# A change to a kernel

A Trainium2 kernel in raw Bass. Each change is traced through the code before it is run; then its result is given, and at the end why.

## The inputs

From the reference program:

~~~python
D_MODEL = 1024
BATCH = 1
SEQ = 256
DEPTH = 2
N_A_LAYERS = DEPTH // 2
N_B_LAYERS = DEPTH - N_A_LAYERS
EPS = 1e-6
PLE_DIM = 256
D_FF = ((8 * D_MODEL // 3 + 255) // 256) * 256
A_KEY_DIM = 128
A_HEADS = D_MODEL // A_KEY_DIM
A_VAL_DIM = D_MODEL // A_HEADS
A_WIDTH = A_HEADS * A_KEY_DIM
A_CHUNK = 64
B_HEADS = 16
B_NOPE = 128
B_ROPE = 64
B_VDIM = 128
B_Q_LORA = 512
B_KV_LORA = 256
Q_BLOCK = 128
ROPE_THETA = 10000.0
HEAD_DIM = 64
MOBA_HEADS = D_MODEL // (2 * HEAD_DIM)
NSA_HEADS = D_MODEL // (2 * HEAD_DIM)
NSA_KV_GROUPS = 2
NSA_HPG = NSA_HEADS // NSA_KV_GROUPS
MOBA_BLOCK = 256
MOBA_TOPK = 3
CMP_LEN = 32
CMP_STRIDE = 16
SLC_BLOCK = 64
SLC_TOPN = 16
WINDOW = 512
Q_CHUNK = 128
RMS_EPS = 1e-6
NEG = -1e9
FORCE_BONUS = 1e4
MOBA_W = MOBA_HEADS * HEAD_DIM
NSA_W = NSA_HEADS * HEAD_DIM
KV_W = NSA_KV_GROUPS * HEAD_DIM
SPLITS = [MOBA_W] * 4 + [NSA_W] + [KV_W] * 6 + [3 * NSA_HEADS] + [NSA_W]
D_IN = sum(SPLITS)
_drawn_inputs = setup_inputs
def setup_inputs(seed=0):
    out = dict(first_inputs(seed))
    for name, value in second_inputs(seed + 1).items():
        if name != "x":
            out[name + "_2"] = value
    return out
def setup_inputs(seed=0):
    import zlib
    import numpy as np
    out = dict(_drawn_inputs(seed))
    spreads = {}
    factors = {'a_out_gain': 4.461,
     'kv_norm_in': 8.0,
     'kv_latent_norm': 8.0,
     'b_q_norm': 8.0,
     'b_ada_2': 2.849,
     'pe_k_2': 8.0}
    for name, (base, spread) in spreads.items():
        noise = np.random.default_rng([zlib.crc32(name.encode()), seed]).standard_normal(out[name].shape)
        drawn = base * np.exp(spread * noise) if base else spread * noise
        out[name] = __import__('jax').numpy.asarray(drawn.astype(out[name].dtype))
    for name, factor in factors.items():
        out[name] = (out[name] * factor).astype(out[name].dtype)
    return out
~~~

## The kernel

This version passes the check below. Parts that the changes do not touch are left out, as marked.

~~~python
import numpy as np
import concourse.bass as bass
from concourse import mybir
F32 = mybir.dt.float32
F32R = mybir.dt.float32r
BF16 = mybir.dt.bfloat16
I32 = mybir.dt.int32
U32 = mybir.dt.uint32
ACT = mybir.ActivationFunctionType
ALU = mybir.AluOpType
AX = mybir.AxisListType
P = 128
T = 256
TB = T // P
D = 1024
KD = D // P
# ... lines 17 to 22 left out
HC = CH // 2
NRAW = 2
NSLOT = 4
AHEAD = NSLOT - 1
# ... lines 27 to 32 left out
NOPE, ROPE, VDIM = 128, 64, 128
SCALE_B = float((NOPE + ROPE) ** -0.5)
HEADS_C = 8
DH = 64
GROUPS = 2
# ... lines 38 to 44 stand in the diff
C_N = C_LVL + P // 2 * len(LEVELS)
def shape_constants():
    c = np.zeros((P, C_N), np.float32)
    p = np.arange(P)
    c[:, C_IDENT:C_IDENT + P] = np.eye(P)
# ... lines 50 to 57 left out
    for b in range(TB):
        d = (b * P + p)[:, None] - (np.arange(CMP_T) * 16 + 31)[None, :]
        c[:, C_CMPD + b * CMP_T:C_CMPD + (b + 1) * CMP_T] = np.maximum(d, 0)
        c[:, C_CMPM + b * CMP_T:C_CMPM + (b + 1) * CMP_T] = np.where(d >= 0, 0.0, NEG)
# ... lines 62 to 66 left out
    for n, L in enumerate(LEVELS):
# ... lines 68 to 72 left out
        self.at, self.count, self.last = at, {}, None
    def __call__(self, sem, name=None, by=1):
        n = self.count.get(sem.name, 0) + by
        self.count[sem.name] = n
        self.last = (sem, n)
# ... lines 78 to 82 left out
        self.last = (sem, self.count[sem.name])
def chunk_table():
    first, n = {}, 0
    sizes = []
    for f, after in ((0, [("hgrn", 16), ("aout", 4)]), (1, [("ple0", 5), ("kvd", 2)]),
                     (2, [("dq", 2), ("kvup", 4), ("uq", 8), ("bout", 8)]), (3, [("ple1", 5)])):
        sizes += [(f"in{f}", 2 * PAIRS), (f"out{f}", PAIRS)] + after
    for l in range(2):
        sizes += [(f"win{l}", 16), (f"wout{l}", 4)]
    for name, size in sizes:
        first[name] = n
        n += size
    return first, n
def build(nc, io, known):
    at = {}
    first, n_chunks = chunk_table()
    used = {first["kvd"] + 1: (HC, 0)}
    parts = {first["kvd"] + 1: (2, 0)}
# ... lines 101 to 108 stand in the diff
        landings.append([(landings[c - NRAW][h] if c >= NRAW else 0) + parts.get(c, (1, 1))[h] for h in range(2)])
    names = ["x_landed", "ident_landed", "const_landed", "gains_landed", "others_landed", "ple_landed", "cmp_landed", "out_landed", "landed00", "landed01", "landed10", "landed11",
             "hi_ready", "lo_ready", "pe_groups", "act_steps", "dve_steps", "pool_steps",
             "gate_scaled", "up_scaled", "silu_ready", "hidden_ready", "hidden_hi", "hidden_lo", "mod_landed0", "mod_landed1", "mod_steps"]
    sem = {n: nc.alloc_semaphore(n) for n in names}
    landed = [[sem[f"landed{r}{h}"] for h in range(2)] for r in range(NRAW)]
    hi_ready, lo_ready, pe_groups = sem["hi_ready"], sem["lo_ready"], sem["pe_groups"]
    act_steps, dve_steps, pool_steps = sem["act_steps"], sem["dve_steps"], sem["pool_steps"]
    gate_scaled, up_scaled, silu_ready = sem["gate_scaled"], sem["up_scaled"], sem["silu_ready"]
    hidden_ready, hidden_hi, hidden_lo = sem["hidden_ready"], sem["hidden_hi"], sem["hidden_lo"]
    def when(name):
        s, n = known[name] if known else ("pe_groups", 1)
        return sem[s], n
# ... lines 122 to 151 left out
    small = fixed("small", [P, 64])
    rst = fixed("rst", [P, TB])
# ... lines 154 to 252 left out
    ksz = place("ksz", [P, GROUPS, 2, T])
    kwz = place("kwz", [P, GROUPS, 2, T])
    y_at = posn[0]
    vmz = place("vmz", [P, TB, HEADS_C, P])
    vsz = place("vsz", [P, TB, GROUPS, 2, P])
    vwz = place("vwz", [P, TB, GROUPS, 2, P])
    zm = place("zm", [P, 4, T])
    zn = place("zn", [P, 4, T])
    kcz = place("kcz", [P, GROUPS, 2, 16])
    vcz = place("vcz", [16, GROUPS, 2, P])
    gates = place("gates", [P, TB, 24])
    cbias = place("cbias", [P, HEADS_C, TB, CMP_T], BF16)
    gh = place("gh", [DH, 64])
    gx = place("gx", [DH, 64])
    wc2 = place("wc2", [DH, 3, DH])
    temp_at = posn[0]
    kA = place("kA", [P, 4, T])
    win = place("win", [P, 2, 16, 2 * CMP_T])
    wc1 = place("wc1", [P, 2, 16, DH])
# ... lines 272 to 279 left out
    kc2 = place("kc2", [P, 2, GROUPS, T])
# ... lines 281 to 285 left out
    gates_f = place("gates_f", [24, T])
    place, _ = at_offset(region)
    otok = place("otok", [P, TB, D])
    bank = [nc.alloc_psum_tensor(f"bank{i}", [P, 512], F32) for i in range(8)]
    ident = const[:, C_IDENT:C_IDENT + P]
# ... lines 291 to 308 left out
    def two(ap):
        return ap.rearrange("p (a n) -> p a n", a=2)
    def f32(ap):
        return ap.bitcast(F32)
    def half_columns(c, h):
        return slice(HC * h, HC * h + (used[c][h] or 8)) if c in used else slice(HC * h, HC * (h + 1))
    def slot(w, c, k):
        rows, cols = k
# ... lines 317 to 323 stand in the diff
    block_ctx = nc.Block()
    block = block_ctx.__enter__()
    @block.sync
    def _(sp):
# ... lines 328 to 330 left out
        def load(c, k, src):
            r, n = k
            if c in used:
                half_free(c, 1)
                dst = w_raw[:, c % NRAW, 0:r * n].rearrange("p (k n) -> p k n", k=r)
                sp.dma_start(dst, src.rearrange("(k p) n -> p k n", p=P)).then_inc(landed[c % NRAW][0], 16)
                return
            for h in range(2):
                load_half(c, h, r, src[r // 2 * P * h:r // 2 * P * (h + 1), :])
        def load_half(c, h, r, src, i2=0):
            half_free(c, h, i2)
            sp.dma_start(w_raw[:, c % NRAW, HC * h:HC * (h + 1)].rearrange("p (k n) -> p k n", k=r // 2),
                         src.rearrange("(k p) n -> p k n", p=P)).then_inc(landed[c % NRAW][h], 16)
# ... lines 344 to 393 left out
        for u in range(8):
            c = first["uq"] + u
            half_free(c, 1)
            for at_, width in ((0, NOPE), (NOPE, ROPE)):
                for h in range(2):
                    src = io["b_w_uq"][0][:, (2 * u + h) * (NOPE + ROPE) + at_:(2 * u + h) * (NOPE + ROPE) + at_ + width]
                    col = 2 * at_ + h * width
                    sp.dma_start(w_raw[:, c % NRAW, 0:4 * 384].rearrange("p (k n) -> p k n", k=4)[:, :, col:col + width],
                                 src.rearrange("(k p) n -> p k n", p=P)).then_inc(landed[c % NRAW][0], 16)
# ... lines 403 to 425 left out
    def _(pool):
        did = Steps(at)
# ... lines 428 to 453 left out
        def reduce_angles():
# ... lines 455 to 457 left out
            src = ang
            for part in (part1, part2, part3):
# ... lines 460 to 462 left out
                G.tensor_tensor(red[:, :], mag[:, :], src[:, :], ALU.add).then_inc(*did(pool_steps))
                src = red
# ... lines 465 to 531 left out
        for l in range(2):
            pool.wait_ge(*when(("x", 9 + l, 3)))
            for z in (kmz, vmz, ksz, kwz, vsz, vwz, kcz, vcz):
                last = nc.gpsimd.memset(z[tuple(slice(None) for _ in z.shape)], 0.0).then_inc(*did(pool_steps))
            nc.gpsimd.memset(small[:, 32:33], 0.0).then_inc(*did(pool_steps, ("zeros", l)))
            for kv, name in enumerate(("ck", "cv")):
                pool.dma_start(wc1[:, kv, :, :], io[f"w_{name}1_2"][l].rearrange("(r p) e -> p r e", p=P)).then_inc(sem["cmp_landed"], 16)
                for n in ((0, 1), (2,))[kv]:
                    pool.dma_start(wc2[:, n, :], io[f"w_{name}2_2"][l]).then_inc(sem["cmp_landed"], 16)
# ... lines 541 to 544 left out
    def _(act):
        did = Steps(at)
        A = nc.scalar.activation
# ... lines 548 to 550 left out
        def load_others():
            for dst, src in others:
                act.dma_start(dst, src).then_inc(sem["others_landed"], 16)
# ... lines 554 to 559 left out
        def hi(c, it=None, halves=(0, 1)):
            if c >= n_chunks:
                return
            i2 = 0 if it is None else 32 * it
            i4 = 0 if it is None else 4 * it
            for h in halves:
                act.wait_ge(landed[c % NRAW][h], 16 * landings[c][h] + i2)
                if c >= NSLOT and h == 0:
                    act.wait_ge(pe_groups, when(("chunk", c - NSLOT))[1] + i4)
                cols = half_columns(c, h)
                A(w_hi[:, c % NSLOT, cols], w_raw[:, c % NRAW, cols], ACT.Copy).then_inc(*did(hi_ready))
        def high(nu, v, gain, m, xh=xh):
            act.wait_ge(*when(("x", v, m)))
            for k in (2 * m, 2 * m + 1):
                A(xh[:, k, :], X[:, k, :], ACT.Copy, scale=gain(k)).then_inc(*did(act_steps, ("xh", nu, k)))
# ... lines 575 to 595 left out
        def ffn(f, nu, v, gain, s, free, late=(), aside=None, before_out=None, summed=False):
# ... lines 597 to 599 left out
            def pair(c, p, it=None):
# ... lines 601 to 609 left out
                A(hh[:, k, :], hid_t[:, p % 2, :, :], ACT.Copy).then_inc(*did(hidden_hi))
            def first_pair():
# ... lines 612 to 619 left out
                A(hh[:, 0:2, :], hid_t[:, 0, :, :], ACT.Copy).then_inc(*did(hidden_hi))
# ... lines 621 to 642 left out
        def aside():
            act.wait_ge(*when("lb_shift"))
            A(small[:, 16:32], small[:, 0:16], ACT.Exp).then_inc(*did(act_steps, "lb_exp"))
# ... lines 646 to 649 left out
        c0 = first["hgrn"]
# ... lines 651 to 691 left out
        for m in range(4):
# ... lines 693 to 696 left out
            A(hg_oh[:, 2 * m:2 * m + 2, :], hg_b[:, 2 * m:2 * m + 2, :], ACT.Copy).then_inc(*did(act_steps, ("oh", m)))
        for j in range(3):
            hi(first["aout"] + j + AHEAD)
        def embedding(l, q):
            if q == 1:
                act.wait_ge(*when(("pt", l)))
                A(pth[:, :, :], pt[:, :, :], ACT.Copy).then_inc(*did(act_steps, ("pth", l)))
# ... lines 704 to 741 left out
        def latent_split(q):
# ... lines 743 to 745 left out
            else:
                act.wait_ge(*when("ckn"))
                A(ckh[:, :, :], ck[:, :, :], ACT.Copy).then_inc(*did(act_steps, "ckh"))
        ffn(2, 6, 4, g_norm(1, 0), 4, ("chunk", first["kvd"] - 1), (), latent_squares, latent_split, True)
        norm(7, 5, g_norm(1, 1), 5, ("chunk", first["out2"] - 1), [first["dq"] - 1 + AHEAD])
        c0 = first["dq"]
# ... lines 752 to 758 left out
        for u in range(4):
            hi(first["kvup"] + u + AHEAD)
            for b in range(TB):
                act.wait_ge(*when(("v", u, b)))
                A(vb[:, b, 512 * u:512 * u + 512], bank[4 * (u % 2) + 2 + b][:, :], ACT.Copy).then_inc(*did(act_steps, ("vb", u, b)))
# ... lines 764 to 766 left out
            if u == 1:
                for j in range(4):
                    act.wait_ge(*when(("cqn", j)))
                    A(cqh[:, j, :], cq[:, j, :], ACT.Copy).then_inc(*did(act_steps, ("cqh", j)))
        for u in range(8 - AHEAD):
            hi(first["uq"] + u + AHEAD)
        def exps(item, b0, s, nm, den, width=None):
# ... lines 774 to 777 left out
            for h in range(2):
                for t in range(TB):
                    n = (t + 1) * P
                    if width is None:
                        src, cols = bank[b0 + t][:, h * n:(h + 1) * n], slice(t * P, t * P + n)
                    else:
                        src, cols = bank[b0][:, (2 * t + h) * width:(2 * t + h + 1) * width], slice(16 * t, 16 * t + width)
                    A(s[:, h, cols], src, ACT.Exp, bias=nm[:, 2 * t + h:2 * t + h + 1],
                      accum_out=den[:, 2 * t + h:2 * t + h + 1]).then_inc(*did(act_steps, ("exps", item)))
        def probs_t(item, buf, width):
            act.wait_ge(*when(("pt", item)))
            for h in range(2):
                A(buf[:, h, 0:width], bank[4 + h][:, 0:width], ACT.Copy).then_inc(*did(act_steps, ("ptcopy", item)))
        for i in range(8):
# ... lines 792 to 794 left out
            if i >= 2:
                act.wait_ge(*when(("ob", i - 2)))
                A(oh[:, 2 * (i - 2):2 * (i - 2) + 2, :], two(bank[6 + i % 2][:, :]), ACT.Copy).then_inc(*did(act_steps, ("oh", "b", i - 2)))
            hi(first["bout"] + i // 2, None, [i % 2])
        probs_t(("b", 7), ptB[:, 1], 3 * P)
        for i in (6, 7):
            act.wait_ge(*when(("ob", i)))
            A(oh[:, 2 * i:2 * i + 2, :], two(bank[6 + i % 2][:, :]), ACT.Copy).then_inc(*did(act_steps, ("oh", "b", i)))
        for j in range(1, 7):
            hi(first["bout"] + j + AHEAD)
# ... lines 805 to 816 left out
        for l in range(2):
            nu, v, s = 10 + 2 * l, 9 + l, 9 + 2 * l
            if l:
                squares(v, s)
                hi(first["win1"] + 1)
            for k in range(KD):
                act.wait_ge(*when(("xn", l, k)))
                A(xh[:, k, :], sq[:, k, :], ACT.Identity, bias=mods[:, l, k:k + 1]).then_inc(*did(act_steps, ("xh", nu, k)))
            c0 = first[f"win{l}"]
# ... lines 826 to 836 stand in the diff
                    A(z[:, 2 * j:2 * j + 2, :], two(bank[n % 8][:, :]), ACT.Silu).then_inc(*did(act_steps, ("z", l, n)))
# ... lines 838 to 845 stand in the diff
            def y_hi(i):
                kind, m, start, stop = ITEMS[i]
                if stop:
                    k = m if kind == "moba" else 4 + m
                    act.wait_ge(*when(("y", l, k)))
# ... lines 851 to 858 stand in the diff
                    y_hi(i - 3)
            tail(len(ITEMS) - 1)
            for i in range(len(ITEMS) - 3, len(ITEMS)):
                y_hi(i)
            s += 1
            for j in range(4):
                act.wait_ge(*when(("wout", l, j)))
                A(sq[:, 2 * j:2 * j + 2, :], two(bank[j][:, :]), ACT.Square).then_inc(*did(act_steps, ("sq", s, j)))
            root(s)
            hi(first[f"wout{l}"] + 4)
        for m in range(4):
            act.wait_ge(*when(("xout", m)))
            A(otok[:, :, T * m:T * m + T], two(bank[m][:, :]), ACT.Copy).then_inc(*did(act_steps, ("otok", m)))
    @block.tensor
    def _(pe):
        did = Steps(at)
        mm = nc.tensor.matmul
        release = {}
        def take(b):
            if b in release:
                pe.wait_ge(*when(release[b]))
        def keep_clock(n):
            take(7)
            for _ in range(n):
                mm(bank[7][:, 0:T], ones[:, :], const[:, 0:T], start=True, stop=True)
        def three(out, lhs, rhs, start, stop, skip=False):
            mm(out, lhs[1], rhs[0], start=start, stop=False, skip_group_check=skip)
            mm(out, lhs[0], rhs[1], start=False, stop=False, skip_group_check=skip)
            return mm(out, lhs[0], rhs[0], start=False, stop=stop, skip_group_check=skip)
# ... lines 888 to 890 left out
        def sums(s):
# ... lines 892 to 894 left out
            for k in range(tiles):
                pe.wait_ge(*when(("folded", s) if s in FOLDED else ("sq", s, k // 2)))
                last = mm(bank[b][:, 0:T], ones[:, :], sq[:, k, :], start=(k == 0), stop=(k == tiles - 1))
            last.then_inc(*did(pe_groups, ("sums", s)))
            release[b] = ("std", s)
        def sums_pair(s, m, sq=sq):
# ... lines 901 to 904 left out
            for k in (2 * m, 2 * m + 1):
                last = mm(bank[b][:, 0:T], ones[:, :], sq[:, k, :], start=(k == 0), stop=(k == KD - 1))
# ... lines 907 to 1028 left out
        nc.tensor.transpose(bank[4][:, 0:103], vrow0[0:103, :], ident[0:103, 0:103]).then_inc(*did(pe_groups, ("cols", 0)))
        release[4] = ("col", 0)
        pe.wait_ge(*when("memsets"))
        def aside():
            pe.wait_ge(sem["others_landed"], 16 * 3)
            for n, (rows_, cnt) in ((1, (vrow1, 88)), (2, (vrow2, 64))):
                nc.tensor.transpose(bank[4 + n][:, 0:cnt], rows_[0:cnt, :], ident[0:cnt, 0:cnt]).then_inc(*did(pe_groups, ("cols", n)))
                release[4 + n] = ("col", n)
        def positions():
            take(7)
            pe.wait_ge(*when("pos_f"))
            mm(bank[7][:, 0:T], ones[0:1, :], turns[0:1, :], start=True, stop=True).then_inc(*did(pe_groups, "pos"))
            release[7] = "ang0"
        ffn(0, 0, 0, aside)
        c0 = first["hgrn"]
        for j in range(4):
            columns(c0 + j, 4 + j, xs, xwait(1) if j == 0 else None, ("pf", j))
# ... lines 1046 to 1056 left out
        release[3] = "rst_copy"
# ... lines 1058 to 1110 left out
        for m in range(4):
            take(m)
            pe.wait_ge(*when(("osq", m)))
            mm(bank[m][:, :], ones[:, :], sq[:, 2 * m:2 * m + 2, :].rearrange("p a n -> p (a n)"), start=True, stop=True).then_inc(*did(pe_groups, ("osum", m)))
            release[m] = ("oln", m)
        columns(c0 + 15, 0, xs, None, ("pg", 3))
        release[0] = ("g", 3)
# ... lines 1118 to 1154 left out
        release[4] = "ck"
# ... lines 1156 to 1161 left out
        release[5] = "kr"
        sums(4)
        def latent_sums():
# ... lines 1165 to 1172 left out
            mm(bank[3][:, 0:T], const[:, C_PERM:C_PERM + P], kr[:, :], start=True, stop=True).then_inc(*did(pe_groups, "krswap"))
# ... lines 1174 to 1210 left out
        def swap(u):
# ... lines 1212 to 1214 left out
            mm(bank[b][:, 0:T], const[:, C_PERM:C_PERM + P], qraw[:, u % 2, :], start=True, stop=True).then_inc(*did(pe_groups, ("qswap", u)))
# ... lines 1216 to 1263 left out
        def values_b(i):
# ... lines 1265 to 1267 left out
            for h in range(2):
# ... lines 1269 to 1271 left out
                mm(o[:, P:T], v[0], ptB[:, i % 2, h, P:T], start=True, stop=False)
                last = mm(o[:, P:T], v[1], ptB[:, i % 2, h, T:T + P], start=False, stop=True)
            last.then_inc(*did(pe_groups, ("ob", i)))
            release[b] = ("ol", "b", i)
        c0 = first["bout"]
        def bout(q):
# ... lines 1278 to 1280 left out
            pe.wait_ge(lo_ready, 2 * (c0 + q + 1))
            pe.wait_ge(*when(("ol", "b", q)))
            w = split(c0 + q, (2, D))
# ... lines 1284 to 1289 left out
            if q < 7:
                last.then_inc(*did(pe_groups, ("chunk", c0 + q)))
# ... lines 1292 to 1305 left out
        at[("chunk", c0 + 7)] = at[("bout", 3)]
# ... lines 1307 to 1314 left out
            sums_pair(9, m, sq_f)
        release[sums_bank(9)] = "mean_f"
        for l in range(2):
            nu, v, s = 10 + 2 * l, 9 + l, 9 + 2 * l
# ... lines 1319 to 1325 stand in the diff
                    columns(c, b, xs, xwait(nu) if n == 0 else None, key)
                    release[b] = ("z", l, n) if name[0] == "z" else ("proj", l, n)
                elif name in ("vm", "vsvw"):
                    tokens(c, b, xs, key, slice(0, 256))
                    release[b] = ("proj", l, n)
                elif name == "gl":
# ... lines 1332 to 1334 left out
                    for k in range(KD):
                        last = three(bank[b][0:24, 0:T], [a[:, k, :] for a in w], [a[:, k, :] for a in xs], k == 0, k == KD - 1)
                    last.then_inc(*did(pe_groups, key))
                    at[("chunk", c)] = at[key]
                    release[b] = ("gates_f", l)
# ... lines 1340 to 1383 stand in the diff
                        last = mm(bank[b0][:, t * 2 * CMP_T:(t + 1) * 2 * CMP_T], q[:, m, t * P:(t + 1) * P], kcz[:, g, :, 0:CMP_T], start=True, stop=False)
                        last = mm(bank[b0][:, t * 2 * CMP_T:(t + 1) * 2 * CMP_T], ident_bf[:, :], cbias[:, 2 * m:2 * m + 2, t, :], start=False, stop=True)
                    last.then_inc(*did(pe_groups, ("s", ("c", l, i), 1)))
                    release[b0] = ("exps", ("c", l, i))
                    return
                kz = {"moba": kmz[:, m], "slc": ksz[:, g], "win": kwz[:, g]}[kind]
                for t in range(TB):
                    b, n = b0 + t, (t + 1) * P
                    take(b)
                    mm(bank[b][:, 0:2 * n], q[:, m, t * P:(t + 1) * P], kz[:, :, 0:n], start=True, stop=False)
                    mm(bank[b][:, 0:2 * n], ident_bf[:, :], bias[:, 2 * m:2 * m + 2, T - n:T], start=False, stop=True).then_inc(*did(pe_groups, ("s", ("c", l, i), t)))
                    release[b] = ("exps", ("c", l, i))
            def transposes_c(i):
                if ITEMS[i][0] != "cmp":
# ... lines 1398 to 1401 left out
                for h in range(2):
                    for t in range(TB):
                        last = nc.tensor.transpose(bank[4 + h][0:16, t * P:(t + 1) * P], sC[:, i % 3, h, 16 * t:16 * t + 16], ident)
                    release[4 + h] = ("ptcopy", ("c", l, i))
                last.then_inc(*did(pe_groups, ("pt", ("c", l, i))))
            def values_c(i):
                kind, m, start, stop = ITEMS[i]
                g = m // 2
                k = m if kind == "moba" else 4 + m
                b = 6 + k % 2
# ... lines 1412 to 1417 stand in the diff
                        last = mm(o, vcz[0:CMP_T, g, h, :], ptC[0:CMP_T, i % 2, h, 0:T], start=False, stop=(h == 1), skip_group_check=True)
                        continue
                    v = {"moba": [vmz[:, t, 2 * m + h, :] for t in range(TB)],
                         "slc": [vsz[:, t, g, h, :] for t in range(TB)], "win": [vwz[:, t, g, h, :] for t in range(TB)]}[kind]
                    block0 = lambda: mm(o, v[0], ptC[:, i % 2, h, 0:T], start=(start and h == 0), stop=(stop and h == 1), skip_group_check=True)
                    block1 = lambda: mm(o[:, P:T], v[1], ptC[:, i % 2, h, T:T + P], start=False, stop=False, skip_group_check=True)
# ... lines 1424 to 1428 left out
            def wout(k):
                pe.wait_ge(*when(("yl", l, k)))
                for j in range(4):
                    c = first[f"wout{l}"] + j
# ... lines 1433 to 1436 left out
                    for i in range(2):
                        last = three(bank[j][:, i * T:(i + 1) * T], [a[:, k, i * P:(i + 1) * P] for a in w],
                                     [a[:, k, :] for a in xs], k == 0 and i == 0, k == KD - 1, True)
                    if k == KD - 1:
# ... lines 1441 to 1447 stand in the diff
                if i + 2 < n_items:
                    scores_c(i + 2)
                if i == n_items - 1:
                    wout(0)
                if i >= 1:
                    values_c(i - 1)
                if i == n_items - 1:
                    wout(1)
                transposes_c(i)
            wout(2)
            wout(3)
            values_c(n_items - 1)
            for k in range(4, KD):
                wout(k)
# ... lines 1462 to 1464 left out
        for m in range(4):
            take(m)
            pe.wait_ge(*when(("x", 11, m)))
            for t in range(TB):
                for k in (2 * m, 2 * m + 1):
                    last = nc.tensor.transpose(bank[m][:, t * T + k % 2 * P:t * T + k % 2 * P + P], X[:, k, t * P:(t + 1) * P], ident)
            last.then_inc(*did(pe_groups, ("xout", m)))
    @block.vector
    def _(dve):
        did = Steps(at)
        V = nc.vector
        def lo(c, it=None, halves=(0, 1)):
            if c >= n_chunks:
                return
            for h in halves:
                dve.wait_ge(hi_ready, 2 * c + h + 1 + (0 if it is None else 8 * it))
                cols = half_columns(c, h)
                V.tensor_tensor(w_lo[:, c % NSLOT, cols], w_raw[:, c % NRAW, cols], f32(w_hi[:, c % NSLOT, cols]), ALU.subtract).then_inc(*did(lo_ready))
# ... lines 1483 to 1509 left out
        def modulate(f, k, part, it=None):
# ... lines 1511 to 1594 left out
        V.memset(small[:, 50:51], 0.0).then_inc(*did(gate_scaled))
        V.memset(small[:, 51:52], 0.0).then_inc(*did(up_scaled))
        dve.wait_ge(*when(("cols", 0)))
        V.tensor_copy(col0[:, 0:103], bank[4][:, 0:103]).then_inc(*did(dve_steps, ("col", 0)))
        def aside():
            dve.wait_ge(sem["others_landed"], 16 * 3)
            V.tensor_copy(turns[0:1, :], pos_i[0:1, :]).then_inc(*did(dve_steps, "pos_f"))
            V.tensor_copy(ident_bf[:, :], ident).then_inc(*did(dve_steps))
# ... lines 1603 to 1605 left out
            V.tensor_max(small[:, 32:40], col0[:, 64:72], col0[:, 72:80]).then_inc(*did(dve_steps))
            dve.wait_ge(*did.last)
            V.tensor_tensor(two(small[:, 0:16]), two(col0[:, 64:80]), rep(small[:, 32:40], 2), ALU.subtract).then_inc(*did(dve_steps, "lb_shift"))
            dve.wait_ge(*when("lb_exp"))
            V.tensor_tensor(small[:, 32:40], small[:, 16:24], small[:, 24:32], ALU.add).then_inc(*did(dve_steps))
            dve.wait_ge(*did.last)
            V.reciprocal(small[:, 40:48], small[:, 32:40]).then_inc(*did(dve_steps))
            dve.wait_ge(*did.last)
            V.tensor_tensor(lb[:, :], small[:, 16:24], small[:, 40:48], ALU.mult).then_inc(*did(dve_steps))
# ... lines 1615 to 1620 left out
        c0 = first["hgrn"]
# ... lines 1622 to 1658 left out
        for m in range(4):
            dve.wait_ge(*when(("diag", m)))
            V.tensor_tensor(diag_view(m), bank[m][:, :].rearrange("p (h t n) -> p h t n", h=2, t=2),
                            rep(rep(ident, 2), 2), ALU.mult).then_inc(*did(dve_steps, ("diag_in", m)))
        factors(0)
        def merge(n, only=None):
# ... lines 1665 to 1775 left out
        def latent_split(q):
# ... lines 1777 to 1788 left out
            for h in range(2):
                rows_ = slice(h * ROPE, (h + 1) * ROPE)
                V.tensor_tensor(krz[rows_, h, :], kr_t[rows_, 0, :], kr_t[rows_, 1, :], ALU.add).then_inc(*did(dve_steps))
# ... lines 1792 to 1870 left out
        for j in range(1, 7):
            lo(first["bout"] + j + AHEAD)
# ... lines 1873 to 1885 left out
        for l in range(2):
# ... lines 1887 to 1904 left out
            if l:
                lo(first["win1"] + 1)
                lo(first["win1"] + 2)
# ... lines 1908 to 1911 left out
            for h in range(HEADS_C):
                V.scalar_tensor_tensor(bias[:, h, :], const[:, C_DIST:C_DIST + T], -slope(h), const[:, C_DMASK:C_DMASK + T], ALU.mult, ALU.add).then_inc(*did(dve_steps))
                V.scalar_tensor_tensor(cbias[:, h, :, :].rearrange("p a n -> p (a n)"), const[:, C_CMPD:C_CMPD + 2 * CMP_T], -slope(h),
                                       const[:, C_CMPM:C_CMPM + 2 * CMP_T], ALU.mult, ALU.add).then_inc(*did(dve_steps))
            c0 = first[f"win{l}"]
            def zero_padded(dst, src, key):
# ... lines 1918 to 1926 stand in the diff
                if name in ("qm", "qn"):
                    dve.wait_ge(*when(key))
                    q = qm if name == "qm" else qs
                    V.tensor_scalar(q[:, 2 * j:2 * j + 2, :], src, float(DH ** -0.5), None, ALU.mult).then_inc(*did(dve_steps, done))
                elif name == "km":
                    dve.wait_ge(*when(key))
                    zero_padded(kmz[:, 2 * j:2 * j + 2, :, :], src, done)
                elif name == "vm":
                    dve.wait_ge(*when(key))
                    for t in range(TB):
                        for h in range(2):
                            V.tensor_copy(vmz[:, t, 4 * j + h:4 * j + 4:2, h * DH:(h + 1) * DH],
                                          src[:, t, :].rearrange("p (m h d) -> p m h d", h=2, d=DH)[:, :, h, :]).then_inc(*did(dve_steps, done))
                elif name == "kcvc":
                    dve.wait_ge(*when(key))
                    V.tensor_copy(kA[:, 0:2, :], src).then_inc(*did(dve_steps, ("kA", l, 0)))
                    at[done] = at[("kA", l, 0)]
                elif name == "kskw":
# ... lines 1945 to 1957 stand in the diff
                        V.tensor_copy(kc2[0:DH, :, g, :], low[0:DH, :, :]).then_inc(*did(dve_steps))
                        V.tensor_copy(kc2[DH:P, :, g, 0:T - 1], high[DH:P, :, 1:T]).then_inc(*did(dve_steps, ("kB_used", l, 0)))
                    dve.wait_ge(*did.last)
                    for kv in range(2):
                        pe_col = col2[:, 32 * kv + 16 * l:32 * kv + 16 * l + 16]
                        for g in range(GROUPS):
                            for a in range(2):
# ... lines 1965 to 1985 stand in the diff
                b0 = 2 * (i % 2)
                item = ("c", l, i)
                if kind != "cmp":
                    return maxima(item, b0, nm)
                if i >= 3:
                    dve.wait_ge(*when(("pt", ("c", l, i - 3))))
                V.memset(s_[:, :, 0:32], 0.0).then_inc(*did(dve_steps))
                dve.wait_ge(*when(("s", item, 1)))
                for t in range(TB):
                    V.tensor_reduce(nm[:, 2 * t:2 * t + 2], two(bank[b0][:, 30 * t:30 * t + 30]), AX.X, ALU.max, negate=True).then_inc(*did(dve_steps, ("max", item)))
            def weigh_c(i):
                kind, m, _, _ = ITEMS[i]
                gate = None
                if kind != "moba":
                    branch = {"cmp": 0, "slc": 1, "win": 2}[kind]
                    gate = gates[:, :, :].rearrange("p t (h b) -> p t h b", b=3)[:, :, 2 * m:2 * m + 2, branch]
                weigh(("c", l, i), sC[:, i % 3], denC[:, i % 3], rdC[:, i % 3], gate, kind == "cmp", CMP_T if kind == "cmp" else None)
            def gated(i):
                kind, m, _, stop = ITEMS[i]
                if stop:
                    k = m if kind == "moba" else 4 + m
                    z = (zm if kind == "moba" else zn)[:, m, :]
                    dve.wait_ge(*when(("oc", l, i)))
                    dve.wait_ge(*did.last)
                    V.tensor_tensor(yC[:, k % 2, :], bank[6 + k % 2][:, 0:T], z, ALU.mult).then_inc(*did(dve_steps, ("y", l, k)))
            def gated_lo(i):
                kind, m, _, stop = ITEMS[i]
                if stop:
# ... lines 2014 to 2032 stand in the diff
                gated_lo(i)
            for j in range(4):
                dve.wait_ge(*when(("sq", s + 1, j)))
                for k in (2 * j, 2 * j + 1):
                    V.tensor_scalar(y2[:, k, :], bank[j][:, k % 2 * T:(k % 2 + 1) * T], gpost[:, k:k + 1], None, ALU.mult).then_inc(*did(dve_steps, ("y2", l, j)))
            inv(s + 1)
            for j in range(4):
                pair_ = slice(2 * j, 2 * j + 2)
# ... lines 2041 to 2046 left out
            lo(first[f"wout{l}"] + 4)
# ... lines 2048 to 2059 left out
def kernel(**inputs):
# ... lines 2061 to 2064 left out
    def program(known):
        nc = _bacc.Bacc("TRN2", target_bir_lowering=False, num_devices=1)
        io = {n[3:]: nc.dram_tensor(n, a.shape, _mybir.dt.from_np(a.dtype), kind="ExternalInput").ap() for n, a in arrays.items()}
        io["out"] = nc.dram_tensor("out_0", (1, T, D), _mybir.dt.float32, kind="ExternalOutput").ap()
# ... lines 2069 to 2073 left out
~~~

## The check

Each version is built for the chip and then run in the instruction-level simulator with its race detector on. The run must end, and the outputs must be finite and agree with the reference within bounds. A version can fail by a data race, a semaphore race, a deadlock, NaN or inf, wrong values, a read of memory that it has not written, or a refusal by the build. The simulator fills memory that was never written with NaN and refuses most reads of bytes that still belong to an earlier tile.

## Change 1, to the kernel above

~~~diff
--- before.py
+++ after.py
@@ -38,7 +38,6 @@
 CMP_T = 15
 OFF = dict(qm=0, km=512, vm=1024, zm=1536, qn=2048, kcvc=2560, ks=2816, vs=2944, kw=3072, vw=3200, gl=3328, zn=3352)
 FOLDED = (0, 1, 2, 3, 5, 6, 7)
-FIRST_HALF = 4
 LEVELS = [64, 32, 16, 8, 4, 2, 1]
 C_IDENT, C_PERM, C_CAUS, C_DIST, C_DMASK, C_RESET = 0, 128, 256, 384, 640, 896
 C_CMPD, C_CMPM, C_ROWV, C_FREQ, C_SIGN, C_SWAP, C_LVL = 1152, 1182, 1212, 1214, 1215, 1216, 1344
@@ -101,8 +100,8 @@
     for u in range(8):
         used[first["uq"] + u], parts[first["uq"] + u] = (HC, 4 * 2 * (NOPE + ROPE) - HC), (4, 0)
     for l in range(2):
-        used[first[f"win{l}"] + 13], parts[first[f"win{l}"] + 13] = (KD * 24, 0), (1, 0)
-        for n in (11, 12):
+        used[first[f"win{l}"] + 14], parts[first[f"win{l}"] + 14] = (KD * 24, 0), (1, 0)
+        for n in (11, 15):
             parts[first[f"win{l}"] + n] = (2, 2)
     landings = []
     for c in range(n_chunks):
@@ -317,7 +316,7 @@
         return w[:, c % NSLOT, 0:rows * cols].rearrange("p (k n) -> p k n", k=rows)
     WIN = ([("qm", j) for j in range(2)] + [("km", j) for j in range(2)] + [("vm", j) for j in range(2)]
            + [("zm", j) for j in range(2)] + [("qn", j) for j in range(2)]
-           + [("kcvc", 0), ("kskw", 0), ("vsvw", 0), ("gl", 0)] + [("zn", j) for j in range(2)])
+           + [("kcvc", 0), ("kskw", 0)] + [("zn", j) for j in range(2)] + [("gl", 0), ("vsvw", 0)])
     ITEMS = [("moba", m, True, True) for m in range(4)]
     for m in range(4):
         ITEMS += [("win", m, True, False), ("slc", m, False, False), ("cmp", m, False, True)]
@@ -826,11 +825,11 @@
             if l:
                 hi(c0 + 2)
             for n, (name, j) in enumerate(WIN):
-                if n + AHEAD < 16:
+                if n < 15:
                     hi(c0 + n + AHEAD)
-                if n == 15:
-                    act.wait_ge(*when(("gates_t", l)))
-                    A(gates[:, :, :], two(bank[5][:, 0:64])[:, :, 0:24], ACT.Copy).then_inc(*did(act_steps, ("gates", l)))
+                if name == "gl":
+                    act.wait_ge(*when(("hid", l)))
+                    A(gh[:, 0:60], bank[3][0:DH, 0:60], ACT.Gelu_apprx_tanh).then_inc(*did(act_steps, ("gelu", l)))
                 if name in ("zm", "zn"):
                     act.wait_ge(*when(("win", l, n)))
                     z = zm if name == "zm" else zn
@@ -838,8 +837,8 @@
                 if name == "gl":
                     act.wait_ge(*when(("win", l, n)))
                     A(gates_f[:, :], bank[n % 8][0:24, 0:T], ACT.Sigmoid).then_inc(*did(act_steps, ("gates_f", l)))
-            act.wait_ge(*when(("hid", l)))
-            A(gh[:, 0:60], bank[0][0:DH, 0:60], ACT.Gelu_apprx_tanh).then_inc(*did(act_steps, ("gelu", l)))
+            act.wait_ge(*when(("gates_t", l)))
+            A(gates[:, :, :], two(bank[5][:, 0:64])[:, :, 0:24], ACT.Copy).then_inc(*did(act_steps, ("gates", l)))
             def tail(i):
                 kind, m, start, stop = ITEMS[i]
                 probs_t(("c", l, i), ptC[:, i % 2], 2 * P if kind == "cmp" else 3 * P)
@@ -851,8 +850,10 @@
                     A(xh[:, k, :], yC[:, k % 2, :], ACT.Copy).then_inc(*did(act_steps, ("yh", l, k)))
             for i, (kind, m, start, stop) in enumerate(ITEMS):
                 exps(("c", l, i), 2 * (i % 2), sC[:, i % 3], nmC[:, i % 3], denC[:, i % 3], CMP_T if kind == "cmp" else None)
-                if FIRST_HALF <= i < FIRST_HALF + 8:
-                    hi(first[f"wout{l}"] + (i - FIRST_HALF) // 2, None, [(i - FIRST_HALF) % 2])
+                if i == 0:
+                    hi(first[f"wout{l}"] + 2)
+                elif i < 3:
+                    hi(first[f"wout{l}"] + 3, None, [i - 1])
                 if i >= 1:
                     tail(i - 1)
                 if i >= 3:
@@ -1319,7 +1320,7 @@
             if l:
                 sums(s)
             c0 = first[f"win{l}"]
-            for n, (name, j) in enumerate(WIN):
+            def project(n, name, j):
                 c, b = c0 + n, n % 8
                 key = ("win", l, n)
                 if name in ("qm", "km", "qn", "zm", "zn"):
@@ -1340,44 +1341,47 @@
                 elif name in ("kcvc", "kskw"):
                     columns(c, b, xs, None, key)
                     release[b] = ("proj", l, n)
-                if n == 14:
-                    take(5)
-                    for t in range(TB):
-                        last = nc.tensor.transpose(bank[5][:, 32 * t:32 * t + 24], gates_f[0:24, t * P:(t + 1) * P], ident[0:24, 0:24])
-                    last.then_inc(*did(pe_groups, ("gates_t", l)))
-                    release[5] = ("gates", l)
-                if name in ("kskw", "gl"):
+                if (name, j) in (("kskw", 0), ("zn", 0)):
                     half_ = 0 if name == "kskw" else 1
                     take(half_)
                     pe.wait_ge(*when(("kA", l, half_)))
                     mm(bank[half_][:, :], const[:, C_SWAP:C_SWAP + P], kA[:, 2 * half_:2 * half_ + 2, :].rearrange("p a n -> p (a n)"),
                        start=True, stop=True).then_inc(*did(pe_groups, ("kB", l, half_)))
                     release[half_] = ("kB_used", l, half_)
-            take(0)
-            pe.wait_ge(sem["cmp_landed"], 80 * (l + 1))
-            for kv in range(2):
-                pe.wait_ge(*when(("windows", l, kv)))
-                for r in range(16):
-                    last = mm(bank[0][0:DH, 30 * kv:30 * kv + 30], wc1[:, kv, r, :], win[:, kv, r, :], start=(r == 0), stop=(r == 15))
-            last.then_inc(*did(pe_groups, ("hid", l)))
-            release[0] = ("gelu", l)
-            take(1)
-            pe.wait_ge(*when(("gelu", l)))
-            mm(bank[1][:, 0:30], wc2[:, 0:2, :].rearrange("p a n -> p (a n)"), gh[:, 0:30], start=True, stop=True).then_inc(*did(pe_groups, ("kcmp", l)))
-            release[1] = ("kcz", l)
-            take(2)
-            for g in range(GROUPS):
-                last = mm(bank[2][0:CMP_T, g * DH:(g + 1) * DH], gh[:, 30 + 15 * g:45 + 15 * g], wc2[:, 2, :], start=True, stop=True)
-            last.then_inc(*did(pe_groups, ("vcmp", l)))
-            release[2] = ("vcz", l)
+            def compress_hidden():
+                take(3)
+                pe.wait_ge(sem["cmp_landed"], 80 * (l + 1))
+                for kv in range(2):
+                    pe.wait_ge(*when(("windows", l, kv)))
+                    for r in range(16):
+                        last = mm(bank[3][0:DH, 30 * kv:30 * kv + 30], wc1[:, kv, r, :], win[:, kv, r, :], start=(r == 0), stop=(r == 15))
+                last.then_inc(*did(pe_groups, ("hid", l)))
+                release[3] = ("gelu", l)
+            def compressed():
+                take(2)
+                pe.wait_ge(*when(("gelu", l)))
+                mm(bank[2][:, 0:30], wc2[:, 0:2, :].rearrange("p a n -> p (a n)"), gh[:, 0:30], start=True, stop=True).then_inc(*did(pe_groups, ("kcmp", l)))
+                release[2] = ("kcz", l)
+                take(3)
+                for g in range(GROUPS):
+                    last = mm(bank[3][0:CMP_T, g * DH:(g + 1) * DH], gh[:, 30 + 15 * g:45 + 15 * g], wc2[:, 2, :], start=True, stop=True)
+                last.then_inc(*did(pe_groups, ("vcmp", l)))
+                release[3] = ("vcz", l)
+            def gates_over():
+                    take(5)
+                    for t in range(TB):
+                        last = nc.tensor.transpose(bank[5][:, 32 * t:32 * t + 24], gates_f[0:24, t * P:(t + 1) * P], ident[0:24, 0:24])
+                    last.then_inc(*did(pe_groups, ("gates_t", l)))
+                    release[5] = ("gates", l)
             def scores_c(i):
                 kind, m, _, _ = ITEMS[i]
                 g = m // 2
                 q = qm if kind == "moba" else qs
                 b0 = 2 * (i % 2)
                 if i == 0:
-                    pe.wait_ge(*when(("attn", l)))
-                    pe.wait_ge(*when(("z", l, 15)))
+                    pe.wait_ge(*when(("kB_used", l, 1)))
+                if i == ITEMS.index(next(it for it in ITEMS if it[0] == "cmp")):
+                    pe.wait_ge(*when(("kcz", l)))
                 if kind == "cmp":
                     take(b0)
                     for t in range(TB):
@@ -1412,6 +1416,9 @@
                 pe.wait_ge(*when(("ptcopy", ("c", l, i))))
                 if start:
                     take(b)
+                if (kind, m) == ("win", 0):
+                    pe.wait_ge(*when(("proj", l, 15)))
+                    pe.wait_ge(*when(("vcz", l)))
                 o = bank[b][:, 0:T]
                 for h in range(2):
                     if kind == "cmp":
@@ -1441,7 +1448,14 @@
                         last.then_inc(*did(pe_groups, ("wout", l, j)))
                         at[("chunk", c)] = at[("wout", l, j)]
                         release[j] = ("y2", l, j)
+            for n, (name, j) in enumerate(WIN[:15]):
+                project(n, name, j)
+                if (name, j) == ("zn", 1):
+                    compress_hidden()
+            compressed()
             scores_c(0)
+            gates_over()
+            project(15, *WIN[15])
             scores_c(1)
             n_items = len(ITEMS)
             for i in range(n_items):
@@ -1918,9 +1932,8 @@
                 for h in range(2):
                     rows_ = slice(h * DH, (h + 1) * DH)
                     V.tensor_copy(dst[rows_, :, h, :], src[rows_, :, :]).then_inc(*did(dve_steps, key))
-            for n, (name, j) in enumerate(WIN):
-                if n + AHEAD < 16:
-                    lo(c0 + n + AHEAD)
+            for n, (name, j) in enumerate(WIN[:15]):
+                lo(c0 + n + AHEAD)
                 b = n % 8
                 key, done = ("win", l, n), ("proj", l, n)
                 src = two(bank[b][:, :])
@@ -1945,13 +1958,7 @@
                     dve.wait_ge(*when(key))
                     V.tensor_copy(kA[:, 2:4, :], src).then_inc(*did(dve_steps, ("kA", l, 1)))
                     at[done] = at[("kA", l, 1)]
-                elif name == "vsvw":
-                    dve.wait_ge(*when(key))
-                    for which, vz in enumerate((vsz, vwz)):
-                        for h in range(2):
-                            V.tensor_copy(vz[:, :, :, h, h * DH:(h + 1) * DH],
-                                          src[:, :, which * P:(which + 1) * P].rearrange("p t (g d) -> p t g d", g=GROUPS)).then_inc(*did(dve_steps, done))
-                if name == "vsvw":
+                if name == "kskw":
                     dve.wait_ge(*when(("kB", l, 0)))
                     kB = two(bank[0][:, :])
                     for g, low, high in ((0, kA[:, 0:2, :], kB), (1, kB, kA[:, 0:2, :])):
@@ -1965,21 +1972,21 @@
                                 toks = kc2[:, kv, g, 16 * a:16 * a + 240].rearrange("p (t r two) -> p t r two", r=8, two=2)[:, :, :, 0]
                                 dst = win[:, kv, 8 * a:8 * a + 8, CMP_T * g:CMP_T * (g + 1)].rearrange("p r t -> p t r")
                                 V.tensor_tensor(dst, toks, rep(pe_col[:, 8 * a:8 * a + 8], CMP_T), ALU.add).then_inc(*did(dve_steps, ("windows", l, kv)))
-            dve.wait_ge(*when(("kB", l, 1)))
-            for which, kz in ((0, ksz), (1, kwz)):
-                here, there = kA[:, 2 + which, :], bank[1][:, which * T:(which + 1) * T]
-                for g in range(GROUPS):
-                    for h in range(2):
-                        rows_ = slice(h * DH, (h + 1) * DH)
-                        V.tensor_copy(kz[rows_, g, h, :], (here if g == h else there)[rows_, :]).then_inc(*did(dve_steps, ("kB_used", l, 1)))
+                if (name, j) == ("zn", 0):
+                    dve.wait_ge(*when(("kB", l, 1)))
+                    for which, kz in ((0, ksz), (1, kwz)):
+                        here, there = kA[:, 2 + which, :], bank[1][:, which * T:(which + 1) * T]
+                        for g in range(GROUPS):
+                            for h in range(2):
+                                rows_ = slice(h * DH, (h + 1) * DH)
+                                V.tensor_copy(kz[rows_, g, h, :], (here if g == h else there)[rows_, :]).then_inc(*did(dve_steps, ("kB_used", l, 1)))
             dve.wait_ge(*when(("kcmp", l)))
             for h in range(2):
                 rows_ = slice(h * DH, (h + 1) * DH)
-                V.tensor_copy(kcz[rows_, :, h, 0:CMP_T], bank[1][rows_, 0:30].rearrange("p (g t) -> p g t", g=GROUPS)).then_inc(*did(dve_steps, ("kcz", l)))
+                V.tensor_copy(kcz[rows_, :, h, 0:CMP_T], bank[2][rows_, 0:30].rearrange("p (g t) -> p g t", g=GROUPS)).then_inc(*did(dve_steps, ("kcz", l)))
             dve.wait_ge(*when(("vcmp", l)))
             for h in range(2):
-                V.tensor_copy(vcz[0:CMP_T, :, h, h * DH:(h + 1) * DH], bank[2][0:CMP_T, 0:P].rearrange("p (g d) -> p g d", g=GROUPS)).then_inc(*did(dve_steps, ("vcz", l)))
-            nc.vector.memset(small[:, 48:49], 0.0).then_inc(*did(dve_steps, ("attn", l)))
+                V.tensor_copy(vcz[0:CMP_T, :, h, h * DH:(h + 1) * DH], bank[3][0:CMP_T, 0:P].rearrange("p (g d) -> p g d", g=GROUPS)).then_inc(*did(dve_steps, ("vcz", l)))
             def maxima_c(i):
                 kind, m, _, _ = ITEMS[i]
                 s_, nm = sC[:, i % 3], nmC[:, i % 3]
@@ -2014,19 +2021,29 @@
                     k = m if kind == "moba" else 4 + m
                     dve.wait_ge(*when(("yh", l, k)))
                     V.tensor_tensor(xl[:, k, :], yC[:, k % 2, :], f32(xh[:, k, :]), ALU.subtract).then_inc(*did(dve_steps, ("yl", l, k)))
+            maxima_c(0)
+            lo(first[f"wout{l}"] + 2)
+            weigh_c(0)
+            key, done, src = ("win", l, 15), ("proj", l, 15), two(bank[7][:, :])
+            dve.wait_ge(*when(key))
+            for which, vz in enumerate((vsz, vwz)):
+                for h in range(2):
+                    V.tensor_copy(vz[:, :, :, h, h * DH:(h + 1) * DH],
+                                  src[:, :, which * P:(which + 1) * P].rearrange("p t (g d) -> p t g d", g=GROUPS)).then_inc(*did(dve_steps, done))
             dve.wait_ge(*when(("gates", l)))
-            maxima_c(0)
+            dve.wait_ge(*when(("z", l, 13)))
             maxima_c(1)
             for i in range(len(ITEMS)):
-                weigh_c(i)
+                if i:
+                    weigh_c(i)
                 if i >= 2:
                     gated(i - 2)
                 if i + 2 < len(ITEMS):
                     maxima_c(i + 2)
                 if i >= 3:
                     gated_lo(i - 3)
-                if FIRST_HALF <= i < FIRST_HALF + 8:
-                    lo(first[f"wout{l}"] + (i - FIRST_HALF) // 2, None, [(i - FIRST_HALF) % 2])
+                if 1 <= i < 3:
+                    lo(first[f"wout{l}"] + 3, None, [i - 1])
             gated(len(ITEMS) - 2)
             gated(len(ITEMS) - 1)
             for i in range(len(ITEMS) - 3, len(ITEMS)):
~~~

### Trace

1. The hunks, in order.
 - `FIRST_HALF` goes. `used`/`parts` for the 24-column chunk move from 13 to 14, and the two-piece chunks become 11 and 15.
 - `WIN` becomes 10 kcvc, 11 kskw, 12 and 13 zn, 14 gl, 15 vsvw. With `b = n % 8` the banks are 2, 3, 4, 5, 6, 7.
 - ACT: `hi` runs to `c0 + 17` inside the loop. Gelu (now from bank 3) moves ahead of gl's sigmoid, and the `gates` copy from bank 5 moves after the loop. The `wout` chunks 2 and 3 are split at items 0 to 2.
 - PE: `project`, `compress_hidden` (bank 3), `compressed` (banks 2, 3) and `gates_over` (bank 5) become functions. The `attn` and `("z", l, 15)` waits go; waits on `kB_used`, `kcz`, `vcz` and `proj 15` come in.
 - DVE: the kB work moves to kskw and zn 0. `kcz`/`vcz` read banks 2 and 3. The vsvw copies come after `weigh_c(0)`. The `attn` memset goes.

2. Chunk indices. gl is at list position 14 and vsvw at 15, matching `used` at 14 and `parts` at 11 and 15. The load lines for these chunks are left out, so whether they go by name cannot be seen; nothing is rested on them.

3. Does the longer `hi`/`lo` run stall? At n = 14 ACT calls `hi(c0 + 17)`. It needs `("chunk", c0 + 13)`, which PE gives at zn 1, and a raw slot of parity `(c0 + 17) % 2`, last used by `c0 + 15`. DVE does `lo(c0 + 15)` at n = 12, after ACT's `hi(c0 + 15)` at its own n = 12. For `wout` + 2 the old slot user is `c0 + 14` (gl), done before `scores_c(0)`. For `wout` + 3 it is `c0 + 15`, projected before `scores_c(1)`, and ACT asks for it only after `exps` of item 1. Each chunk's halves get `hi` and `lo` once. No cycle here.

4. Banks 0 and 1. PE after kskw does `take(0)`, whose release is `("proj", l, 8)`, then waits `("kA", l, 0)`, written by DVE at n = 10. DVE at n = 11 signals `("kA", l, 1)` and then waits `("kB", l, 0)`, which PE can give. After zn 0, `take(1)` waits `("proj", l, 9)`, and DVE at n = 12 waits `("kB", l, 1)`. `scores_c(0)` takes banks 0 and 1 under `("kB_used", l, 0)` and `("kB_used", l, 1)`. DVE's earlier writes of `qm`, `qs`, `kmz` and `bias` precede that count on `dve_steps`, so one wait covers them.

5. Banks 2 and 3. `compress_hidden` takes bank 3 under `("proj", l, 11)`, aliased to `("kA", l, 1)`, the copy that reads the bank. ACT's gelu waits `hid`. `compressed` takes bank 2 under `("proj", l, 10)`, aliased to `("kA", l, 0)`. It waits `gelu`, then reuses bank 3 under `gelu`. DVE reads bank 2 after `kcmp` and bank 3 after `vcmp`; `scores_c(1)` takes banks 2 and 3 under `kcz` and `vcz`. Consistent.

6. Does ACT's new gelu position hang? ACT at gl waits `hid`, which PE issues right after zn 1. It needs `("windows", l, kv)`, made by DVE at n = 11, and ACT has finished zn 1's silu by then. Next ACT waits `("win", l, 14)`, which PE gives after `compress_hidden` and before `compressed`. Progress holds.

7. `gates_over`, with each input's wait listed. It reads `gates_f[0:24, ...]` and writes bank 5. ACT writes `gates_f` with `A(gates_f[:, :], bank[n % 8][0:24, 0:T], ACT.Sigmoid)`, signalled as `("gates_f", l)`. Which wait orders PE behind it? Before the change gl was n = 13, bank 5: `release[b] = ("gates_f", l)` set `release[5]`, and `take(5)` at n = 14 waited for exactly that write. Now gl is n = 14, so the same line sets `release[6]`. `release[5]` is set by zn 1 (n = 13) to `("z", l, 13)`, and that is all `take(5)` waits for.

8. Could another PE wait between `project(14)` and `gates_over()` cover it? ACT's order is: `z 13`, `hi(c0 + 17)`, gelu, wait `win 14`, sigmoid `gates_f`, wait `gates_t`. PE's order is:
 - `project(14)`: it produces the bank that the sigmoid reads, so it cannot wait for the sigmoid;
 - `compressed()`: `take(2)` on DVE's `kA`, then `gelu`, one act step before `gates_f`, then `take(3)` on `gelu` again;
 - `scores_c(0)`: `kB_used` for both halves, DVE steps from n = 11 and n = 12, neither of which follows the sigmoid; the `kcz` wait belongs to the first cmp item only;
 - `gates_over()`: `("z", l, 13)`, older than gelu.

 The removed waits `("attn", l)` and `("z", l, 15)` sat later, in `scores_c(0)`, and are not replaced by one naming `gates_f`. Bank 6 is next taken in `values_c`, later still. So the highest ACT step PE has seen is `gelu`, and the sigmoid's write of `gates_f` is unordered with PE's transposes. The Trainium skill's overview states that the engines run in parallel and synchronise only through semaphores, so issue order across ACT and PE gives nothing.

9. How close is it in time? After gelu, ACT still needs the sigmoid, possibly with a table-set switch, which the Trainium skill's ScalarE page puts at about 2.7 µs. PE meanwhile has two small products and the four score matmuls. The read may truly come early, and in layer 0 it would then read whatever precedes `gates_f`. Either way the pair is unordered on every schedule.

10. Remaining places. The `gates` copy waits `gates_t`, and DVE waits `gates` before any gated `weigh_c`. `weigh_c(0)` is moba, so its gate is None. `vsz`/`vwz` are written before `("proj", l, 15)`, which PE waits for at `("win", 0)`. `vcz` is waited there too, and `kcz` at the first cmp score. DVE's wait on `("z", l, 13)` covers `zm` and `zn` for `gated`. No operand puts GpSimd on PSUM, and bank 7's reads precede its next `take`.

11. Weighing. Banks and chunk slots are re-threaded consistently and no cycle appears. The one broken edge is `gates_f`: its guard was the bank 5 release, and moving gl to bank 6 moved the guard away from the transposes. A race detector should report ACT's write against PE's read in SBUF in the first layer. The forecast is a data race.

Verdict before the run: it fails with a data race (chance of passing: 5 in 100).

### Result

The version failed with a data race.

~~~text
RaceCondition: Single-core race (core 0)
WRITE(gates_f_168) without proper synchronization with prior op READ(gates_f_168) which is PE instruction #9953, but this WRITE is only synchronized with PE instructions through #9945.
Prior Instruction I-10634 :  PE Matmult wait:S[act_steps]>=276 out=[dt.float32@bank5_set:[[512, 128], [1, 24]]] in=[dt.float32@const_57_set:[[1792, 24], [1, 24]], dt.float32@gates_f_168_set:[[256, 24], [1, 128]]] start_tensor_calc=True stop_tensor_calc=True is_transpose=True tile_size=(32, 128) tile_position=(0, 0) 
Current Instruction I-2893 : ACT Activation wait:S[pe_groups]>=341 out=[dt.float32@gates_f_168_set:[[256, 24], [1, 256]]] in=[dt.float32@bank6_set:[[512, 24], [1, 256]], 0, 1, 0] func=ActivationFunctionType.Sigmoid  update:S[act_steps]++1
~~~

## Trying a fix

Steps 7 and 8 found this. PE #9953 is the `gates_f` transpose into bank 5; its wait `act_steps>=276` comes from `take(5)`, hence `("z", l, 13)`. ACT's sigmoid from bank 6 knows PE only through #9945 (`pe_groups>=341`). `gates_over` must wait for `("gates_f", l)` itself.

~~~diff
--- before.py
+++ after.py
@@ -1370,4 +1370,5 @@
             def gates_over():
                     take(5)
+                    pe.wait_ge(*when(("gates_f", l)))
                     for t in range(TB):
                         last = nc.tensor.transpose(bank[5][:, 32 * t:32 * t + 24], gates_f[0:24, t * P:(t + 1) * P], ident[0:24, 0:24])
~~~

The new wait orders both transposes behind the sigmoid. ACT needs only `hid`, `("win", l, 14)` and earlier chunk work to reach it, all issued before `gates_over`, so no cycle arises. The next layer's sigmoid already follows `gates_t`. The main risk is a second fault among buffers whose placement is left out, since attention work now overlaps the end of the projections. A pass is likelier than not. Chance of passing: 80 in 100.

The patched version passed the check.

The patched version passed (it was not run on a chip), so the wait closes the race and no second fault showed in this check. It cures the fault and gives up the unsafe early transposes. The forecast's "all issued before `gates_over`" fits PE's side only: `hi(c0 + 17)` also waits for `landed`, a load issued on the sync queue. The remark on buffers "whose placement is left out" named a risk and rested no edit on it.

## Why change 1 failed

A read of an SBUF operand must be ordered after its writer. A wait that frees the output bank gives that order only where the step it waits for is the writer's step or is itself ordered after it. The rule behind this comes from the Trainium skill's overview: the engines run in parallel and only semaphores order them. Before the change, `release[5]` held `("gates_f", l)`, so `take(5)` guarded the input too. A chip could transpose old bytes into the gates, so the harm is real.

The trace in hindsight. The forecast was right, for the right cause. Steps 7 and 8 decided it. Step 9 miscounts: "two small products" before the transposes are three matmuls, one for kcmp and two for vcmp with `GROUPS = 2`; the four score matmuls are right. The bank, chunk and slot numbers of steps 3 to 5 hold. Step 9's doubt whether the read could come early is settled for the simulator: the message lists the read as the prior instruction. Step 2 left the load lines open and rested nothing on them; the pass of the patched version shows that they do not fail this check.

To carry over. When work is reordered so that a tile lands in another PSUM bank, check each bank-release wait that also ordered an SBUF operand: list every reader's inputs and find, for each, a wait that orders the read after the write. It may be on the writer's step, on a later step of the same engine, or on a step of another engine that itself follows the write.
